# Regrouping the score tiles of the differential attention: both maps in each job, new PSUM placement and tile order

A Trainium2 kernel in raw Bass, reviewed for correctness before it was run.

## The reference

~~~python
import math
import jax
import jax.numpy as jnp
from jax import lax
import numpy as np
D_MODEL = 1024
BATCH = 1
SEQ = 512
DEPTH = 2
CHUNK = 64
Q_BLOCK = 128
MEM_LEN = 256
BRANCH_D = D_MODEL // 2
N_BRANCH = 3
CONV_D = BRANCH_D
CONV_K = 31
DIFF_HEADS = 4
DIFF_DH = D_MODEL // 16
DIFF_VD = 2 * DIFF_DH
DIFF_D = DIFF_HEADS * DIFF_VD
GMLP_D = BRANCH_D
GMLP_GROUPS = 4
GMLP_GD = GMLP_D // GMLP_GROUPS
GMLP_CHUNK = 128
N_REL_BUCKETS = 32
REL_MAX_DIST = 128
XATTN_HEADS = 4
XATTN_DH = D_MODEL // 8
XATTN_D = XATTN_HEADS * XATTN_DH
D_FF = 2816
FFN_K = 3
EPS = 1e-6
NEG_INF = -1e30
COL_A = 2 * CONV_D
COL_QK = DIFF_HEADS * 2 * DIFF_DH
COL_V = DIFF_D
COL_C = 2 * GMLP_D
COL_G = N_BRANCH * D_MODEL
IN_COLS = COL_A + 2 * COL_QK + COL_V + COL_C + COL_G
SPLITS = (COL_A, COL_A + COL_QK, COL_A + 2 * COL_QK, COL_A + 2 * COL_QK + COL_V, COL_A + 2 * COL_QK + COL_V + COL_C)
kernel_name = 'hybrid_chunk_causal_encoder'
def rms_norm(x, g):
    xf = x.astype(jnp.float32)
    y = xf * lax.rsqrt(jnp.mean(xf * xf, axis=-1, keepdims=True) + EPS)
    return (y * g.astype(jnp.float32)).astype(x.dtype)
def layer_norm(x, g, b):
    xf = x.astype(jnp.float32)
    mu = jnp.mean(xf, axis=-1, keepdims=True)
    var = jnp.mean(jnp.square(xf - mu), axis=-1, keepdims=True)
    y = (xf - mu) * lax.rsqrt(var + EPS)
    return (y * g.astype(jnp.float32) + b.astype(jnp.float32)).astype(x.dtype)
def causal_dwconv(x, w, b):
    k, c = w.shape
    y = lax.conv_general_dilated(x, w[:, None, :], window_strides=(1,), padding=((k - 1, 0),),
                                 dimension_numbers=('NWC', 'WIO', 'NWC'), feature_group_count=c)
    return y + b
def t5_bucket(rel):
    half = N_REL_BUCKETS // 2
    max_exact = half // 2
    n = jnp.abs(rel)
    log_ratio = jnp.log(jnp.maximum(n, 1).astype(jnp.float32) / max_exact) / math.log(REL_MAX_DIST / max_exact)
    large = jnp.minimum(max_exact + (log_ratio * (half - max_exact)).astype(jnp.int32), half - 1)
    return jnp.where(rel > 0, half, 0) + jnp.where(n < max_exact, n, large)
def conformer_branch(pa, conv_w, conv_b, ln_g, ln_b):
    glu = pa[..., :CONV_D] * jax.nn.sigmoid(pa[..., CONV_D:])
    c = causal_dwconv(glu, conv_w, conv_b)
    return jax.nn.silu(layer_norm(c, ln_g, ln_b))
def diff_attention_branch(pq, pk, pv, rel_bias, lam_q1, lam_k1, lam_q2, lam_k2, subln_g, lambda_init):
    b, s, _ = pq.shape
    n_blk = s // Q_BLOCK
    q = pq.reshape(b, n_blk, Q_BLOCK, DIFF_HEADS, 2, DIFF_DH).transpose(1, 0, 2, 3, 4, 5)
    k = pk.reshape(b, s, DIFF_HEADS, 2, DIFF_DH)
    v = pv.reshape(b, s, DIFF_HEADS, DIFF_VD)
    f32 = jnp.float32
    lam = (jnp.exp(jnp.sum(lam_q1.astype(f32) * lam_k1.astype(f32)))
           - jnp.exp(jnp.sum(lam_q2.astype(f32) * lam_k2.astype(f32))) + lambda_init)
    scale = DIFF_DH ** -0.5
    k_pos = jnp.arange(s)
    table = rel_bias.astype(f32)
    def one_block(args):
        q_blk, blk = args
        q_pos = blk * Q_BLOCK + jnp.arange(Q_BLOCK)
        rel = k_pos[None, :] - q_pos[:, None]
        bias = table[t5_bucket(rel)].transpose(2, 0, 1)
        visible = (k_pos[None, :] // CHUNK) <= (q_pos[:, None] // CHUNK)
        logits = jnp.einsum('bqhmd,bkhmd->bhmqk', q_blk, k).astype(f32) * scale + bias[None, :, None]
        logits = jnp.where(visible, logits, NEG_INF)
        p = jax.nn.softmax(logits, axis=-1)
        attn = p[:, :, 0] - lam * p[:, :, 1]
        return jnp.einsum('bhqk,bkhe->bqhe', attn.astype(v.dtype), v)
    o = lax.map(one_block, (q, jnp.arange(n_blk)))
    o = o.transpose(1, 0, 2, 3, 4).reshape(b, s, DIFF_HEADS, DIFF_VD)
    o = rms_norm(o, subln_g) * (1.0 - lambda_init)
    return o.reshape(b, s, DIFF_D)
def gmlp_branch(pc, ln_g, ln_b, w_s, b_s):
    b, s, _ = pc.shape
    z = jax.nn.gelu(pc)
    u, v = z[..., :GMLP_D], z[..., GMLP_D:]
    v = layer_norm(v, ln_g, ln_b).reshape(b, s // GMLP_CHUNK, GMLP_CHUNK, GMLP_GROUPS, GMLP_GD)
    causal = jnp.tril(jnp.ones((GMLP_CHUNK, GMLP_CHUNK), dtype=w_s.dtype))
    sv = jnp.einsum('gts,bnsgc->bntgc', w_s * causal, v) + b_s.T[:, :, None]
    return u * sv.reshape(b, s, GMLP_D)
def hybrid_mixer(h, w_in, gate_b, conv_w, conv_b, conv_ln_g, conv_ln_b, rel_bias,
                 lam_q1, lam_k1, lam_q2, lam_k2, subln_g, gmlp_ln_g, gmlp_ln_b, w_s, b_s,
                 w_br, w_out, lambda_init):
    b, s, _ = h.shape
    proj = h @ w_in
    pa, pq, pk, pv, pc, pg = jnp.split(proj, SPLITS, axis=-1)
    ya = conformer_branch(pa, conv_w, conv_b, conv_ln_g, conv_ln_b)
    yb = diff_attention_branch(pq, pk, pv, rel_bias, lam_q1, lam_k1, lam_q2, lam_k2, subln_g, lambda_init)
    yc = gmlp_branch(pc, gmlp_ln_g, gmlp_ln_b, w_s, b_s)
    gates = jax.nn.sigmoid(pg.reshape(b, s, N_BRANCH, D_MODEL) + gate_b)
    merged = (gates[:, :, 0] * (ya @ w_br[0]) + gates[:, :, 1] * (yb @ w_br[1])
              + gates[:, :, 2] * (yc @ w_br[2]))
    return merged @ w_out
def mem_cross_attention(h, mem, norm_mem_g, w_xq, w_xkv, w_xo):
    b, s, _ = h.shape
    m = mem.shape[1]
    q = (h @ w_xq).reshape(b, s, XATTN_HEADS, XATTN_DH)
    kv = (rms_norm(mem, norm_mem_g) @ w_xkv).reshape(b, m, 2, XATTN_HEADS, XATTN_DH)
    k, v = kv[:, :, 0], kv[:, :, 1]
    logits = jnp.einsum('bqhd,bkhd->bhqk', q, k).astype(jnp.float32) * (XATTN_DH ** -0.5)
    p = jax.nn.softmax(logits, axis=-1)
    o = jnp.einsum('bhqk,bkhd->bqhd', p.astype(v.dtype), v).reshape(b, s, XATTN_D)
    return o @ w_xo
def conv_ffn(h, w_up, ffn_conv_w, ffn_conv_b, w_down):
    up = causal_dwconv(h @ w_up, ffn_conv_w, ffn_conv_b)
    return (jax.nn.silu(up[..., :D_FF]) * up[..., D_FF:]) @ w_down
def setup_inputs(seed: int = 0) -> dict:
    key = jax.random.key(seed)
    ks = jax.random.split(key, 40)
    f32 = jnp.float32
    def nrm(k, shape, scale):
        return jax.random.normal(k, shape, f32) * scale
    def gain(k, shape):
        return 1.0 + nrm(k, shape, 0.05)
    return {
        'x': nrm(ks[0], (BATCH, SEQ, D_MODEL), 1.0),
        'mem': nrm(ks[1], (BATCH, MEM_LEN, D_MODEL), 1.0),
        'rel_bias': nrm(ks[2], (N_REL_BUCKETS, DIFF_HEADS), 0.5),
        'norm_mix_g': gain(ks[3], (DEPTH, D_MODEL)),
        'w_in': nrm(ks[4], (DEPTH, D_MODEL, IN_COLS), D_MODEL ** -0.5),
        'gate_b': nrm(ks[5], (DEPTH, N_BRANCH, D_MODEL), 0.1),
        'conv_w': nrm(ks[6], (DEPTH, CONV_K, CONV_D), CONV_K ** -0.5),
        'conv_b': nrm(ks[7], (DEPTH, CONV_D), 0.02),
        'conv_ln_g': gain(ks[8], (DEPTH, CONV_D)),
        'conv_ln_b': nrm(ks[9], (DEPTH, CONV_D), 0.02),
        'lam_q1': nrm(ks[10], (DEPTH, DIFF_DH), 0.1),
        'lam_k1': nrm(ks[11], (DEPTH, DIFF_DH), 0.1),
        'lam_q2': nrm(ks[12], (DEPTH, DIFF_DH), 0.1),
        'lam_k2': nrm(ks[13], (DEPTH, DIFF_DH), 0.1),
        'subln_g': gain(ks[14], (DEPTH, DIFF_VD)),
        'gmlp_ln_g': gain(ks[15], (DEPTH, GMLP_D)),
        'gmlp_ln_b': nrm(ks[16], (DEPTH, GMLP_D), 0.02),
        'w_s': nrm(ks[17], (DEPTH, GMLP_GROUPS, GMLP_CHUNK, GMLP_CHUNK), GMLP_CHUNK ** -0.5),
        'b_s': gain(ks[18], (DEPTH, GMLP_GROUPS, GMLP_CHUNK)),
        'w_br': nrm(ks[19], (DEPTH, N_BRANCH, BRANCH_D, D_MODEL), BRANCH_D ** -0.5),
        'w_out': nrm(ks[20], (DEPTH, D_MODEL, D_MODEL), D_MODEL ** -0.5),
        'norm_xattn_g': gain(ks[21], (DEPTH, D_MODEL)),
        'norm_mem_g': gain(ks[22], (DEPTH, D_MODEL)),
        'w_xq': nrm(ks[23], (DEPTH, D_MODEL, XATTN_D), D_MODEL ** -0.5),
        'w_xkv': nrm(ks[24], (DEPTH, D_MODEL, 2 * XATTN_D), D_MODEL ** -0.5),
        'w_xo': nrm(ks[25], (DEPTH, XATTN_D, D_MODEL), XATTN_D ** -0.5),
        'norm_ffn_g': gain(ks[26], (DEPTH, D_MODEL)),
        'w_up': nrm(ks[27], (DEPTH, D_MODEL, 2 * D_FF), D_MODEL ** -0.5),
        'ffn_conv_w': nrm(ks[28], (DEPTH, FFN_K, 2 * D_FF), FFN_K ** -0.5),
        'ffn_conv_b': nrm(ks[29], (DEPTH, 2 * D_FF), 0.02),
        'w_down': nrm(ks[30], (DEPTH, D_FF, D_MODEL), D_FF ** -0.5),
        'norm_final_g': gain(ks[31], (D_MODEL,)),
    }
def reference(x, mem, rel_bias, norm_mix_g, w_in, gate_b, conv_w, conv_b, conv_ln_g, conv_ln_b,
              lam_q1, lam_k1, lam_q2, lam_k2, subln_g, gmlp_ln_g, gmlp_ln_b, w_s, b_s, w_br, w_out,
              norm_xattn_g, norm_mem_g, w_xq, w_xkv, w_xo, norm_ffn_g, w_up, ffn_conv_w, ffn_conv_b,
              w_down, norm_final_g):
    for l in range(DEPTH):
        lambda_init = 0.8 - 0.6 * math.exp(-0.3 * l)
        x = x + hybrid_mixer(rms_norm(x, norm_mix_g[l]), w_in[l], gate_b[l], conv_w[l], conv_b[l],
                             conv_ln_g[l], conv_ln_b[l], rel_bias, lam_q1[l], lam_k1[l], lam_q2[l], lam_k2[l],
                             subln_g[l], gmlp_ln_g[l], gmlp_ln_b[l], w_s[l], b_s[l], w_br[l], w_out[l],
                             lambda_init)
        x = x + mem_cross_attention(rms_norm(x, norm_xattn_g[l]), mem, norm_mem_g[l], w_xq[l], w_xkv[l], w_xo[l])
        x = x + conv_ffn(rms_norm(x, norm_ffn_g[l]), w_up[l], ffn_conv_w[l], ffn_conv_b[l], w_down[l])
    return rms_norm(x, norm_final_g)
_drawn_inputs = setup_inputs
def setup_inputs(seed=0):
    import zlib
    import numpy as np
    out = dict(_drawn_inputs(seed))
    spreads = {}
    factors = {'conv_b': 3.041,
     'conv_ln_b': 6.167,
     'lam_k1': 3.563,
     'gmlp_ln_g': 3.746,
     'gmlp_ln_b': 8.0,
     'norm_xattn_g': 8.0,
     'norm_mem_g': 5.744,
     'ffn_conv_b': 3.054}
    for name, (base, spread) in spreads.items():
        noise = np.random.default_rng([zlib.crc32(name.encode()), seed]).standard_normal(out[name].shape)
        drawn = base * np.exp(spread * noise) if base else spread * noise
        out[name] = jnp.asarray(drawn.astype(out[name].dtype))
    for name, factor in factors.items():
        out[name] = (out[name] * factor).astype(out[name].dtype)
    return out
~~~

## The kernel before

This version passed the check below.

Parts that the change does not touch are left out, as marked.

~~~python
import math
from contextlib import ExitStack
import numpy as np
import concourse.bass as bass
from concourse import mybir
F32 = mybir.dt.float32
F32R = mybir.dt.float32r
ALU = mybir.AluOpType
ACT = mybir.ActivationFunctionType
AX = mybir.AxisListType.X
P = 128
D, S, DEPTH, MEM = 1024, 512, 2, 256
KD = D // P
BR = 512
KB = BR // P
TB = S // P
MB = MEM // P
CONV_K = 31
PAD = CONV_K - 1
HEADS = 4
CHUNK = 64
FF = 2816
NF = FF // P
FF_GROUPS = ((0, 2), (2, 4), (6, 4), (10, 4), (14, 4), (18, 4))
UNIT = 2048
EPS = 1e-6
NEG = -1e30
NREL = S + P - 1
# ... lines 29 to 36 left out
NV = _n
def plan():
    seq = []
    u = 0
    def add(kind, arg, new_unit=True):
        nonlocal u
        if new_unit:
# ... lines 44 to 98 left out
ENTRIES = plan()
NU = ENTRIES[-1][0] + 1
NE = len(ENTRIES)
ENTRY_OF = {}
PAIR = []
PREV = []
FIRST_ON = {}
_holder = [None, None, None]
for _i, (_u, _kind, _arg) in enumerate(ENTRIES):
    ENTRY_OF[(_kind, _arg)] = _i
    _allowed = (0, 1, 2) if _u < 12 or _u > 27 else (0, 1)
    if _u in (40, 41):
        _allowed = (1,) if _u == 41 else (0, 2)
    _pair = PAIR[-1] if _kind == "g2" else min(_allowed, key=lambda n: -1 if _holder[n] is None else _holder[n])
    PREV.append(None if _kind == "g2" else _holder[_pair])
    if PREV[-1] is None and _kind != "g2":
        FIRST_ON[_i] = _pair
    PAIR.append(_pair)
    _holder[_pair] = _i
LAST_ON = list(_holder)
TOTAL = DEPTH * NU
assert NU % 2 == 0
NORM_AT = (1, 0)
BY_ACT = {"w", "v", "xk", "xv"}
LAST_UP = max(_u for _u, _kind, _ in ENTRIES if _kind == "up")
LATE = (26, 31, 41, 43, NU - 1)
POOL_TAILS = (*range(12), *range(44, 48), *range(51, NU - 4))
_kinds = {_u: _kind for _u, _kind, _ in ENTRIES}
BEFORE_EVAC = [_u for _u in range(NU) if _u < 32 and _u not in LATE]
AFTER_EVAC = [_u for _u in range(32, NU) if _u not in LATE and _kinds[_u] != "up"]
BRANCH_OF = (2, 0, 1)
CLN = 13
YB_SPLIT = {20: (0, 1), 23: (2,), 26: (3,)}
MEM_SPLIT = {28: (0, 2), 29: (4,), 30: (6,)}
ATT0 = 13
ATT = {}
for _h in range(HEADS):
    ATT.setdefault(ATT0 + 3 * _h, []).append(("A", _h))
    ATT.setdefault(ATT0 + 3 * _h + 1, []).append(("B", _h))
    ATT.setdefault(ATT0 + 3 * _h + 2, []).append(("C", _h))
for _h in range(HEADS):
    ATT.setdefault(ATT0 + 3 * _h + 3, []).insert(0, ("D", _h))
    ATT.setdefault(ATT0 + 3 * _h + 4, []).insert(0, ("E", _h))
SO = [0, 128, 384, 768]
SC_AT = [(4, 0), (4, 128), (5, 0), (6, 0)]
AO = [0, 512, 896, 1152]
AT_AT = [(4, 0), (5, 0), (6, 0), (6, 256)]
C_IN, C_OUT = (0, 1, 4, 5), (2, 3, 0, 6)
CONV_BANK = 6
_taps = [(_i + _n, _t) for _i in (0, 2) for _t in range(CONV_K) for _n in (0, 1)]
CONV_SLOT = {}
for _slot, _n in enumerate((12, 12, 12, 12, 12, 12, 12, 8, 8, 8, 8, 8)):
    CONV_SLOT[1 + _slot], _taps = _taps[:_n], _taps[_n:]
assert not _taps
def gate_at(pos, j):
    return 2 if (pos, j) == (2, 6) else 0
def gate_place(pos, j):
    return pos * 4 + j // 2
def of_unit(what, g):
    return ("unit", f"{what}{g}")
def tail_by_pool(g):
    return g >= 2 and (g - 2) % NU in POOL_TAILS
class Line:
    def __init__(self, name, sem, eng, counts):
        self.name, self.sem, self.eng, self.counts = name, sem, eng, counts
        self.n, self.part = 0, None
        self.marks = {}
    def begin(self, part):
        self.part = part
    def finish(self):
        self.counts.update(self.marks)
    def key(self, x):
        return x if isinstance(x, tuple) else (self.part, x)
    def done(self, ins, *labels):
        self.n += 1
# ... lines 174 to 176 left out
        return ins
    def own(self, independent=0):
        if self.n > independent:
            self.eng.wait_ge(self.sem, self.n - independent)
    def at(self, *labels):
        if "strict" not in self.counts:
# ... lines 183 to 194 left out
def build(nc, x_t, mem_t, units, pvec, bs, lam, w_st, rel_bias, onehot, ident_in, out, counts):
    ctx = ExitStack()
    with ctx:
        def sb(name, shape, dt=F32):
            return ctx.enter_context(nc.sbuf_tensor(name, shape, dt))
        def sem(name):
            return ctx.enter_context(nc.semaphore(name))
# ... lines 202 to 216 left out
        u_sb, vn = merged[:, 0:4, :], merged[:, 4:8, :]
        v_sb = sb("v_sb", [P, TB, BR])
        s_sb = sb("s_sb", [P, 2, 1280])
        att_t = s_sb[:, 1, :]
# ... lines 221 to 251 left out
        ps = ctx.enter_context(nc.psum_tensor("ps", [P, 8, S], F32))
        misc = ps[:, 7, :]
        mem_sums = ps[:, 5, 384:384 + MB]
        strip_dram = nc.dram_tensor("strip_dram", (HEADS, NREL + 1), F32).ap()
        bias_rows = nc.dram_tensor("bias_rows", (HEADS, P * (NREL + 1)), F32).ap()
        bias_tiles = nc.dram_tensor("bias_tiles", (HEADS, P, S), F32).ap()
        wsbs_dram = nc.dram_tensor("wsbs_dram", (DEPTH, 2, P, S), F32).ap()
        resid_dram = nc.dram_tensor("resid_dram", (P, KD, S), F32).ap()
        tensor_done, vector_done = sem("tensor_done"), sem("vector_done")
        scalar_done, gpsimd_done = sem("scalar_done"), sem("gpsimd_done")
        SEMS = {"pe": tensor_done, "dve": vector_done, "act": scalar_done, "pool": gpsimd_done}
# ... lines 263 to 280 left out
        UNIT_KINDS = {}
        for e, (u, kind, arg) in enumerate(ENTRIES):
            UNIT_KINDS.setdefault(u, []).append((e, kind, arg))
        FIRST_OF = {u: es[0][0] for u, es in UNIT_KINDS.items()}
        LAST_OF = {u: [e for e, kind, _ in es if kind != "sv"][-1] for u, es in UNIT_KINDS.items()}
# ... lines 286 to 339 left out
        def _(pool):
# ... lines 341 to 367 left out
            for l in range(DEPTH):
                line.begin(l)
                if l == 0:
                    pool.wait_ge(ws_in, 16 * 2)
                    for lay in range(DEPTH):
                        view = v_sb[:, lay, :].rearrange("p (g t) -> p g t", g=4)
                        line.done(pool.affine_select(out=view, in_=view, compare_op=ALU.is_ge, fill=0.0, base=0,
                                                     pattern=[[0, 4], [1, P]], channel_multiplier=-1), f"ws_mask{lay}")
                power("n0", rs0, ms, 4)
# ... lines 377 to 382 left out
                    if k == 7:
                        pool.wait_ge(masked_out, 16 * HEADS)
                        pool.wait_ge(wsbs_out, 16 * 2 * DEPTH)
                        pool.wait_ge(strip_out, 16)
                        pool.wait_ge(vector_done, line.at((0, "lam_dot")))
                        pool.sem_inc(gpsimd_waited, 1)
                        pool.dma_start(wsbs[:], wsbs_dram.rearrange("l a p s -> l p a s")[l]).then_inc(wsbs_in, 16)
                        for h in range(2):
                            pool.dma_start(bias_t[:, h, :], bias_tiles[h]).then_inc(bias_in[h], 16)
                    if k == 8:
                        power("g", gr, gms, 4)
                        line.own()
                        line.done(pool.tensor_tensor(gneg[:], gneg[:], gr, ALU.mult), "g_shift")
                add_squares("c", KB - 1)
                power("c", rs, ms, 4)
                for h in range(HEADS):
                    power(f"o{h}", ors, oms, 4)
                    if h < HEADS - 2:
                        pool.wait_ge(vector_done, line.at(f"neg1_{h}"))
                        pool.sem_inc(gpsimd_waited, 1)
                        pool.dma_start(bias_t[:, h % 2, :], bias_tiles[h + 2]).then_inc(bias_in[h % 2], 16)
                    if h == 1:
                        pool.wait_ge(vector_done, line.at("ya_tail3"))
                        pool.sem_inc(gpsimd_waited, 1)
                        pool.dma_start(memf, mem_t).then_inc(mem_in, 16)
                    if h == 2:
                        add_squares("mem", KD - 1, MEM)
                power("mem", rs[:, 0:MB], ms[:, 0:MB], MB)
                pool.wait_ge(vector_done, line.at("yb_tail3"))
                pool.sem_inc(gpsimd_waited, 1)
                if l:
                    pool.wait_ge(resid_out, 16 * l)
                pool.dma_start(resid[:], resid_dram if l else x_t).then_inc(resid_in, 16)
                for tag in ("r1", "r2"):
                    add_squares(tag, KD - 1)
                    power(tag, rs, ms, 4)
                for k in POOL_TAILS[12:]:
# ... lines 420 to 423 left out
        def cross_scalar(line, op, first):
            scale = float(P) ** -0.5
            def exps(h):
                for qb in range(TB):
                    bank = (4 if h % 2 == 0 else 0) + qb // 2
                    op(ex[:, h % 2, qb, :], ps[:, bank, MEM * (qb % 2):MEM * (qb % 2) + MEM], ACT.Exp,
                       (f"xexp{h}",), (f"xneg{h}",) + ((f"xT{h - 2}",) if h >= 2 else ()), scale=scale,
                       bias=mneg[:, 4 * (h % 2) + qb:4 * (h % 2) + qb + 1],
                       accum_out=sm[:, 4 * (h % 2) + qb:4 * (h % 2) + qb + 1])
            def probs(h):
                op(atx[:, h % 2, :, :], ps[:, 2:4, :], labels=(f"xat{h}",), needs=(f"xT{h}",))
# ... lines 435 to 451 left out
        def _(act):
# ... lines 453 to 481 left out
            for t in range(KD):
                first_square(0, "n0", t)
            def heads_of_x(tag, scale=1.0, src=None, tiles=range(KD), needs=()):
                for t in tiles:
                    source = tmp[:, t % 4, :] if src is None else src[:, t, :]
                    op(x_hd[:, t, :], source, labels=(f"{tag}_head{t}",), needs=(f"{tag}_src{t}",) + needs, scale=scale)
            def scaled_heads(tag, resid_tag, gains, tiles):
# ... lines 489 to 496 left out
            for l in range(DEPTH):
                line.begin(l)
                for k in range(NU):
                    if k == 41:
                        cross_scalar(line, op, True)
                    for e, kind, arg in UNIT_KINDS[k]:
                        if e == LAST_OF[k] and k in BEFORE_EVAC:
# ... lines 504 to 511 left out
                        elif kind == "u":
                            view = u_sb[:, 2 * arg:2 * arg + 2, :]
                            op(view, view, ACT.Gelu_apprx_tanh, (f"gelu_u{arg}",), (f"ev{e}",))
                        elif kind in ("w", "v"):
                            dst, f = (vn, ACT.Gelu_apprx_tanh) if kind == "w" else (v_sb, ACT.Copy)
                            for t in range(TB):
                                op(dst[:, t, 256 * arg:256 * arg + 256],
                                   ps[:, b + t // 2, 256 * (t % 2):256 * (t % 2) + 256], f, (f"ev{e}",), ("n0_rs",),
# ... lines 520 to 523 left out
                        elif kind in ("gg", "g2"):
# ... lines 525 to 527 left out
                            for i in range(2):
                                view = tmp[:, gate_at(pos, j) + i, :]
                                op(view, view, ACT.Tanh, (f"th_g{pos}_{j + i}",), (f"raw_g{pos}_{j + i}",),
                                   scale=0.5, bias=col(l, "gate_b", BRANCH_OF[pos] * KD + j + i))
                        elif kind == "xk":
                            op(kx[:, 2 * arg:2 * arg + 2, :], ps[:, b:b + 2, 0:MEM], labels=(f"ev{e}",),
                               needs=("mem_tail7",))
                        elif kind == "xv":
                            op(vx[:, :, 256 * arg:256 * arg + 256], ps[:, b:b + 2, 0:256], labels=(f"ev{e}",),
                               needs=("mem_tail7",))
                        elif kind == "up":
                            f0 = 4 * (arg % 2)
                            for i in range(2):
                                c = arg + NF * i
                                op(ft[:, f0 + i, :], tmp[:, 2 * (arg % 2) + i, :], ACT.Identity, (f"lin{arg}_{i}",),
                                   (f"up_src{arg}_{i}",) + ((f"act_tail{arg - 2}",) if arg >= 2 else ()),
                                   scale=col(l, "ffn_w", 3 * c + 2), bias=col(l, "ffn_b", c))
                            next_head(k)
                            op(ft[:, f0 + 2, :], ft[:, f0, :], ACT.Tanh, (f"th_f{arg}",), (f"conv_f{arg}_0",), scale=0.5)
                            op(ring_hd[:, arg % 8, :], ft[:, f0 + 2, :], labels=(f"act_head{arg}",),
                               needs=(f"act_src{arg}",), scale=0.5)
                        if e == LAST_OF[k] and k in AFTER_EVAC:
                            next_head(k)
                    for job, h in ATT.get(k, ()):
                        if job in "AB":
                            m = "AB".index(job)
                            for qb in range(TB):
                                view = s_sb[:, m, SO[qb]:SO[qb] + P * (qb + 1)]
                                op(view, view, ACT.Exp, (f"exp{m}_{h}",), (f"neg{m}_{h}",),
                                   bias=mneg[:, 4 * m + qb:4 * m + qb + 1], accum_out=sm[:, 4 * m + qb:4 * m + qb + 1])
                        elif job == "C":
                            for (bank, c0), o, w in (((4, 0), 0, 512), ((5, 0), 512, 384), ((6, 0), 896, 384)):
                                op(att_t[:, o:o + w], ps[:, bank, c0:c0 + w], labels=(f"att{h}",), needs=(f"C{h}",))
                        elif job == "D":
                            for qb in range(TB):
                                op(junk[:], tmp[:, 2, P * qb:P * qb + P], ACT.Square, (f"oss{h}",), (f"o_raw{h}",),
                                   accum_out=oss[:, qb:qb + 1])
                    if k == 9:
                        for t in range(TB):
                            op(vn[:, t, :], vn[:, t, :], ACT.Identity, ("vn",), ("g_shift",), scale=gr[:, t:t + 1],
                               bias=gneg[:, t:t + 1])
                    if k == CLN:
                        squares("c", lambda t: cg[:, C_OUT[t], PAD:], range(KB), lambda t: (f"c_cent{t}",))
                    if k == CLN + 2:
                        for i in range(KB):
                            z, th = sq[:, i % 2, :], cg[:, 4 if i % 2 else 1, PAD:]
                            op(z, cg[:, C_OUT[i], PAD:], ACT.Identity, (f"z{i}",),
# ... lines 575 to 617 left out
                    if k == 2 and l == 0:
                        op(ld[:], ld[:], ACT.Exp, ("lam_exp",), ("lam_dot",))
            line.finish()
        @block.vector
        def _(dve):
            line = Line("dve", vector_done, dve, counts)
            def op(fn, *labels, needs=(), plain=False, independent=0):
                line.need(SEMS, *needs)
                line.own(independent)
                if plain:
                    dve.sem_inc(vector_waited, 1)
                line.done(fn(), *labels)
            def tail_of_unit(g):
                slot = g % 2
                if g < TOTAL:
                    op(lambda: dve.tensor_tensor(w_tl[:, slot, :], raw[:, slot, :], w_hd[:, slot, :].bitcast(F32),
                                                 ALU.subtract), of_unit("tail", g),
                       needs=(of_unit("head", g),) + ((of_unit("over", g - 2),) if g >= 2 else ()))
            def tail(dst, src, head, label, needs, scale=None):
                if scale is None:
                    op(lambda: dve.tensor_tensor(dst, src, head.bitcast(F32), ALU.subtract), label, needs=needs)
                else:
                    op(lambda: dve.scalar_tensor_tensor(dst, src, scale, head.bitcast(F32), ALU.mult, ALU.subtract),
                       label, needs=needs)
            def last_sum(tag, n, width=S):
                op(lambda: dve.tensor_tensor(ssum[:, 0:width], ssum[:, 0:width], sq[:, 1, 0:width], ALU.add),
                   f"{tag}_all", needs=(f"{tag}_sum{n - 2}", f"{tag}_sq{n - 1}"))
            def mean_square(tag, dst, n, width, label=None):
                op(lambda: dve.tensor_scalar(dst[:, 0:n], misc[:, 0:n], 1.0 / width, EPS, ALU.mult, ALU.add),
                   f"{tag}_ms", needs=(f"{tag}s",))
            def first_tail(lay, t):
                op(lambda: dve.scalar_tensor_tensor(x_tl[:, t, :], resid[:, t, :], col(lay, "g_mix", t),
                                                    x_hd[:, t, :].bitcast(F32), ALU.mult, ALU.subtract),
                   (lay, f"n0_tail{t}"), needs=((lay, f"n0_head{t}"),), independent=1)
            def first_sum(lay, tag, t):
                if t:
# ... lines 654 to 657 left out
            def scaled_tails(tag, gains, tiles):
                for t in tiles:
                    op(lambda: dve.scalar_tensor_tensor(x_tl[:, t, :], resid[:, t, :], col(l, gains, t),
                                                        x_hd[:, t, :].bitcast(F32), ALU.mult, ALU.subtract),
                       f"{tag}_tail{t}", needs=(f"{tag}_head{t}",), independent=1)
            line.begin(0)
            dve.wait_ge(pvec_in, 16)
            half = UNIT // 2
            for t in range(KD):
                dve.wait_ge(x_in[t // 2], 16)
                first_tail(0, t)
                if t == 1:
                    dve.wait_ge(half_in, 16)
                    op(lambda: dve.tensor_copy(w_hd[:, 0, 0:half], raw[:, 0, 0:half]), "half_head", independent=1)
                if t == 3:
                    dve.wait_ge(weights_in[0], 16)
                    op(lambda: dve.tensor_copy(w_hd[:, 0, half:UNIT], raw[:, 0, half:UNIT]), of_unit("head", 0),
                       independent=1)
                if t == 5:
                    for i, (a, w) in enumerate(((0, S), (S, NREL - S))):
                        op(lambda: dve.tensor_copy(strip[:, a:a + w], ps[0:HEADS, 6 + i, 0:w]), "strip_copied",
                           needs=("strip_ps", "strip_clear"))
# ... lines 680 to 684 left out
            for name, w in (("gate_b", 3 * KD), ("conv_w", KB * CONV_K)):
                view = pv_all[:, :, _cols[name]:_cols[name] + w]
                op(lambda: dve.tensor_scalar(view, view, 0.5, None, ALU.mult))
            ldv = ld[:].rearrange("p (l m) -> p l m", l=DEPTH)
            def pcol(name):
# ... lines 690 to 692 left out
                lamv = bias_t[:, 0, :].rearrange("p (l m two d) -> p l m two d", l=DEPTH, m=2, two=2)
                prod = bias_t[:, 1, 0:DEPTH * 128].rearrange("p (l m d) -> p l m d", l=DEPTH, m=2)
                op(lambda: dve.tensor_tensor(prod, lamv[:, :, :, 0, :], lamv[:, :, :, 1, :], ALU.mult))
                op(lambda: dve.reduce_sum(ld[:].rearrange("p (l m) -> p l m", l=DEPTH), prod, AX), "lam_dot")
            def lambdas():
                op(lambda: dve.tensor_tensor(pcol("neg_lam"), ldv[:, :, 1], ldv[:, :, 0], ALU.subtract),
                   needs=("lam_exp",))
                op(lambda: dve.tensor_tensor(pcol("neg_lam"), pcol("neg_lam"), pcol("lam_init"), ALU.subtract))
                op(lambda: dve.tensor_tensor(pcol("sub_g"), pcol("sub_g"), pcol("lam_rest"), ALU.mult))
            def spatial_biases():
                dve.wait_ge(ws_in, 32)
                for lay in range(DEPTH):
                    for g in range(4):
                        dst = v_sb[:, DEPTH + lay, P * g:P * g + P]
                        c = _cols["gln_b"] + g
                        op(lambda: dve.scalar_tensor_tensor(dst, ps[:, 6 + lay, P * g:P * g + P], pv_all[:, lay, c:c + 1],
                                                            dst, ALU.mult, ALU.add), f"bs{lay}_{g}",
                           needs=(f"wsum{lay}",), independent=1)
            def scores(m, h):
                if m == 0:
                    dve.wait_ge(bias_in[h % 2], l * 32 + 16 * (h // 2 + 1))
                for qb in range(TB):
                    bank, c0 = SC_AT[qb]
                    w = P * (qb + 1)
                    free = (f"C{h - 1}" if m == 0 else f"D{h - 1}",) if h else ()
                    op(lambda: dve.tensor_tensor_reduce(
                        out=s_sb[:, m, SO[qb]:SO[qb] + w], in0=ps[:, bank, c0:c0 + w],
                        in1=bias_t[:, h % 2, S - w:S], scale=1.0, scalar=-3.0e38, op0=ALU.add, op1=ALU.max,
                        accum_out=mx[:, 4 * m + qb:4 * m + qb + 1]), f"sc_free{m}_{h}", needs=(f"{'AB'[m]}{h}",) + free,
                       plain=True, independent=min(qb, 1))
                op(lambda: dve.tensor_scalar(mneg[:, 4 * m:4 * m + 4], mx[:, 4 * m:4 * m + 4], -1.0, None, ALU.mult),
                   f"neg{m}_{h}")
            def combine(h):
                op(lambda: dve.reciprocal(rc[:], sm[:]), needs=(f"exp0_{h}", f"exp1_{h}"))
                op(lambda: dve.scalar_tensor_tensor(rc[:, 4:8], rc[:, 4:8], col(l, "neg_lam"), sm[:, 0:4], ALU.mult,
                                                    ALU.mult))
                for qb in range(TB):
                    w = P * (qb + 1)
                    s0, s1 = s_sb[:, 0, SO[qb]:SO[qb] + w], s_sb[:, 1, SO[qb]:SO[qb] + w]
                    op(lambda: dve.scalar_tensor_tensor(s0, s1, rc[:, 4 + qb:5 + qb], s0, ALU.mult, ALU.add),
                       f"probs{h}", independent=min(qb, 1))
            def conv_taps(taps):
                for i, t in taps:
                    acc = ps[:, CONV_BANK + i % 2, :]
                    dst = cg[:, C_OUT[i], PAD:] if t == CONV_K - 1 else acc
                    w = col(l, "conv_w", CONV_K * i + t)
                    src = cg[:, C_IN[i], t:t + S]
                    if t == 0:
                        op(lambda: dve.tensor_scalar(dst, src, w, col(l, "conv_b", i), ALU.mult, ALU.add),
                           independent=1)
                    else:
                        op(lambda: dve.scalar_tensor_tensor(dst, src, w, acc, ALU.mult, ALU.add),
                           independent=1)
            def act_tail(arg):
                tail(ring_tl[:, arg % 8, :], ft[:, 4 * (arg % 2) + 2, :], ring_hd[:, arg % 8, :], f"act_tail{arg}",
                     (f"act_head{arg}",), 0.5)
            def attention_first(k):
                for job, h in ATT.get(k, ()):
                    if job == "D":
                        for qb in range(TB):
                            a = slice(P * qb, P * qb + P)
                            op(lambda: dve.tensor_scalar(tmp[:, 2, a], misc[:, a], rc[:, qb:qb + 1], None, ALU.mult),
                               f"o_raw{h}", needs=(f"D{h}",), independent=min(qb, 1))
                    elif job == "E":
                        op(lambda: dve.tensor_scalar(q_sb[:, h, :], misc, col(l, "sub_g"), None, ALU.mult), f"ot{h}",
                           needs=(f"E{h}",))
                    elif job in "AB":
                        scores("AB".index(job), h)
            def attention_last(k):
                for job, h in ATT.get(k, ()):
                    if job == "D":
                        op(lambda: dve.tensor_scalar(oms[:], oss[:], 1.0 / P, EPS, ALU.mult, ALU.add), f"o{h}_ms",
                           needs=(f"oss{h}",))
                    if job == "B":
                        combine(h)
                for job, h in ATT.get(k, ()):
                    if job == "D":
                        for qb in range(TB):
                            view = tmp[:, 2, P * qb:P * qb + P]
                            op(lambda: dve.tensor_scalar(view, view, ors[:, qb:qb + 1], None, ALU.mult), f"on{h}",
                               needs=(f"o{h}_rs",))
            def cross_maxima(h):
                b0, c = (4 if h % 2 == 0 else 0), 4 * (h % 2)
                op(lambda: dve.tensor_reduce(mx[:, c:c + 4],
                                             ps[:, b0:b0 + 2, :].rearrange("p b (q k) -> p (b q) k", k=MEM),
                                             AX, ALU.max), needs=(f"xqk{h}",))
                op(lambda: dve.tensor_scalar(mneg[:, c:c + 4], mx[:, c:c + 4], -float(P) ** -0.5, None, ALU.mult),
                   f"xneg{h}", needs=(f"xexp{h - 2}",) if h >= 2 else ())
            def normalise(h):
                c = 4 * (h % 2)
                op(lambda: dve.reciprocal(rc[:, c:c + 4], sm[:, c:c + 4]), needs=(f"xexp{h}",))
                for qb in range(TB):
                    view = ex[:, h % 2, qb, :]
                    op(lambda: dve.tensor_scalar(view, view, rc[:, c + qb:c + qb + 1], None, ALU.mult), f"xprob{h}",
                       independent=min(qb, 1))
            def cross_vector():
                for h in range(2, HEADS):
# ... lines 790 to 793 left out
            for l in range(DEPTH):
# ... lines 795 to 800 left out
                for k in range(NU):
# ... lines 802 to 811 left out
                    for e, kind, arg in UNIT_KINDS[k]:
# ... lines 813 to 815 left out
                        if kind == "ab":
                            glu = cg[:, C_IN[arg], PAD:]
                            op(lambda: dve.tensor_tensor(tmp[:, arg % 2, :], ps[:, b + 1, :], r0[:], ALU.mult),
                               f"ab_gate{arg}", needs=(f"e{e}",))
                            op(lambda: dve.tensor_tensor(glu, ps[:, b, :], r0[:], ALU.mult), f"ev{e}", independent=1)
                            op(lambda: dve.scalar_tensor_tensor(glu, tmp[:, arg % 2, :], 1.0, glu, ALU.add, ALU.mult),
                               needs=(f"th_ab{arg}",))
                        elif kind == "u":
                            for i in range(2):
                                op(lambda: dve.tensor_tensor(u_sb[:, 2 * arg + i, :], ps[:, b + i, :], r0[:], ALU.mult),
                                   f"ev{e}", needs=(f"e{e}",), independent=i)
                        elif kind == "q":
                            if l:
                                dve.wait_ge(resid_out, 16 * l)
                            for i in range(2):
                                op(lambda: dve.scalar_tensor_tensor(q_sb[:, 2 * arg + i, :], ps[:, b + i, :], 0.125, r0[:],
                                                                    ALU.mult, ALU.mult), f"ev{e}", needs=(f"e{e}",),
                                   independent=i)
                        elif kind == "k":
                            for i in range(2):
                                op(lambda: dve.tensor_tensor(k_sb[:, 2 * arg + i, :], ps[:, b + i, :], r0[:], ALU.mult),
                                   f"ev{e}", needs=(f"e{e}",), independent=i)
                        elif kind in ("gg", "g2"):
                            pos, j = arg
# ... lines 840 to 1005 left out
        def _(pe):
# ... lines 1007 to 1037 left out
            def by_tokens(e, xh, xl, tiles, unit):
# ... lines 1039 to 1051 left out
                for t in range(tiles):
                    for kc in range(KD):
                        i = pe.matmul(place(t), xh[:, kc, P * t:P * t + P], w_tl[:, slot, 256 * kc:256 * kc + 256],
                                      start=False, stop=kc == KD - 1, skip_group_check=True)
                return i
            def product(e, kind, arg, unit, middle=None):
                slot = unit % 2
                b = banks(e)
                if PREV[e] is not None:
                    pe.wait_ge(evacuated_by(PREV[e]), line.at(f"ev{PREV[e]}"))
                elif e in FIRST_ON and l:
                    last = LAST_ON[FIRST_ON[e]]
                    pe.wait_ge(evacuated_by(last), line.at((l - 1, f"ev{last}")))
                if kind in ("w", "v"):
                    return by_tokens(e, x_hd, x_tl, TB, unit)
                if kind == "xv":
                    return by_tokens(e, m_hd, m_tl, MB, unit)
# ... lines 1069 to 1072 left out
                if kind == "xk":
                    hd, tl, width = m_hd, m_tl, MEM
                    tag = "mem" if arg == 0 else None
                elif kind == "bb":
                    hd, tl, nk = (ya_hd, ya_tl, KB) if BRANCH_OF[arg[0]] == 0 else (y_hd, y_tl, KB)
                    tag = ("yc", "ya", "yb")[arg[0]] if arg[1] == 0 else None
                    base = 0 if arg[1] % 4 == 0 else 1024
                elif kind in ("g1", "g2"):
                    tiles, step = (0,) if kind == "g1" else (1,), 128
                    base = 1024 if kind == "g1" else 0
                elif kind == "xo":
                    hd, tl, nk, step = y_hd, y_tl, KB, 512
                    base = 256 * (arg // 2 % 2)
                    tag = "yx" if arg == 0 else None
                elif kind == "dn":
                    g, j = arg
# ... lines 1089 to 1093 left out
                def block(kc, t):
                    c = base + step * kc + (P * t if len(tiles) == 2 else 0)
                    src = (first + kc) % 8 if kind == "dn" else kc
                    return slice(c, c + P), src, ps[:, b + t, 0:width]
                for kc in range(nk):
                    if tag:
# ... lines 1100 to 1110 left out
                tails_ready(unit)
                for kc in range(nk):
                    for t in tiles:
                        w, src, dst = block(kc, t)
                        i = pe.matmul(dst, w_tl[:, slot, w], hd[:, src, :], start=False, stop=kc == nk - 1)
                return i
            def spatial(e, pair_arg):
                b = banks(e)
                pe.wait_ge(evacuated_by(PREV[e]), line.at(f"ev{PREV[e]}"))
                pe.wait_ge(scalar_done, line.at("vn"))
                pe.wait_ge(wsbs_in, l * 16 + 16)
                for g in (2 * pair_arg, 2 * pair_arg + 1):
                    for n in range(TB):
                        i = pe.matmul(ps[:, b + g % 2, P * n:P * n + P], vn[:, n, P * g:P * g + P],
                                      wsbs[:, 0, P * g:P * g + P], start=True, stop=True)
                return i
            def attention(job, h):
                if job in "AB":
                    m = "AB".index(job)
                    if m:
                        pe.wait_ge(vector_done, line.at(f"sc_free0_{h}"))
                    elif h:
                        pe.wait_ge(scalar_done, line.at(f"att{h - 1}"))
                    else:
                        pe.wait_ge(vector_done, line.at(f"ev{ENTRY_OF['k', 1]}"))
                    rows = slice(64 * m, 64 * m + 64)
                    for qb in range(TB):
                        bank, c0 = SC_AT[qb]
                        i = pe.matmul(ps[:, bank, c0:c0 + P * (qb + 1)], q_sb[rows, h, P * qb:P * qb + P],
                                      k_sb[rows, h, 0:P * (qb + 1)], start=True, stop=True)
                    line.done(i, f"{job}{h}")
                elif job == "C":
                    pe.wait_ge(vector_done, line.at(f"probs{h}"))
                    for kb in range(TB):
                        bank, c0 = AT_AT[kb]
                        for qb in range(kb, TB):
                            c = c0 + P * (qb - kb)
                            s0 = SO[qb] + P * kb
                            i = pe.transpose(ps[:, bank, c:c + P], s_sb[:, 0, s0:s0 + P], ident[:])
                    line.done(i, f"C{h}")
                elif job == "D":
                    pe.wait_ge(scalar_done, line.at(f"att{h}"))
                    pe.wait_ge(vector_done, line.at(f"ot{h - 1}" if h else "c_norm3"))
                    for qb in range(TB):
                        for kb in range(qb + 1):
                            c = AO[kb] + P * (qb - kb)
# ... lines 1157 to 1159 left out
                else:
                    pe.wait_ge(vector_done, line.at(f"on{h}"))
                    for qb in range(TB):
                        i = pe.transpose(misc[:, P * qb:P * qb + P], tmp[:, 2, P * qb:P * qb + P], ident[:])
                    line.done(i, f"E{h}")
            def qk(h):
                pe.wait_ge(vector_done, line.at(f"ev{ENTRY_OF['xq', h // 2]}"))
                pe.wait_ge(scalar_done, line.at(f"xexp{h - 2}" if h >= 2 else f"ev{ENTRY_OF['xv', 1]}"))
                b0 = 4 if h % 2 == 0 else 0
                for qb in range(TB):
                    i = pe.matmul(ps[:, b0 + qb // 2, MEM * (qb % 2):MEM * (qb % 2) + MEM],
                                  qx[:, h, P * qb:P * qb + P], kx[:, h, :], start=True, stop=True)
                line.done(i, f"xqk{h}")
            def first_sums():
# ... lines 1174 to 1179 left out
            def cross():
                def flip(h):
# ... lines 1182 to 1184 left out
                    for m in range(MB):
                        for qb in range(TB):
                            i = pe.transpose(ps[:, 2 + m, P * qb:P * qb + P], ex[:, h % 2, qb, P * m:P * m + P], ident[:])
                    line.done(i, f"xT{h}")
# ... lines 1189 to 1324 left out
def kernel(**inputs):
# ... lines 1326 to 1342 left out
    for last in (False, True):
# ... lines 1344 to 1346 left out
        aps = {n: nc.dram_tensor(n, a.shape, F32, kind="ExternalInput").ap() for n, a in arrays.items()}
        out = nc.dram_tensor("out", (P, KD, S), F32, kind="ExternalOutput").ap()
# ... lines 1349 to 1353 left out
~~~

## The change

The two score maps of a head contract over 64 partitions each, on opposite halves of the PE array. The change mixes both maps in each job, so that neighbouring matmuls use different row halves and different PSUM banks and can overlap. Job A now makes the six tiles of query blocks 0 to 2, and job B makes the two 512-wide tiles of block 3. The maxima, negated maxima, exponentials, bias reloads and waits are renamed and regrouped by job.

~~~diff
--- before.py
+++ after.py
@@ -139,9 +139,11 @@
 for _h in range(HEADS):
     ATT.setdefault(ATT0 + 3 * _h + 3, []).insert(0, ("D", _h))
     ATT.setdefault(ATT0 + 3 * _h + 4, []).insert(0, ("E", _h))
 SO = [0, 128, 384, 768]
-SC_AT = [(4, 0), (4, 128), (5, 0), (6, 0)]
+SC_AT = {(0, 0): (4, 384), (0, 1): (6, 0), (0, 2): (4, 0), (0, 3): (4, 0),
+         (1, 0): (5, 384), (1, 1): (6, 256), (1, 2): (5, 0), (1, 3): (5, 0)}
+TILES_OF = {"A": ((0, 1), (1, 2), (0, 2), (1, 0), (0, 0), (1, 1)), "B": ((0, 3), (1, 3))}
 AO = [0, 512, 896, 1152]
 AT_AT = [(4, 0), (5, 0), (6, 0), (6, 256)]
 C_IN, C_OUT = (0, 1, 4, 5), (2, 3, 0, 6)
 CONV_BANK = 6
@@ -397,9 +399,9 @@
                 power("c", rs, ms, 4)
                 for h in range(HEADS):
                     power(f"o{h}", ors, oms, 4)
                     if h < HEADS - 2:
-                        pool.wait_ge(vector_done, line.at(f"neg1_{h}"))
+                        pool.wait_ge(vector_done, line.at(f"negB_{h}"))
                         pool.sem_inc(gpsimd_waited, 1)
                         pool.dma_start(bias_t[:, h % 2, :], bias_tiles[h + 2]).then_inc(bias_in[h % 2], 16)
                     if h == 1:
                         pool.wait_ge(vector_done, line.at("ya_tail3"))
@@ -549,12 +551,11 @@
                         if e == LAST_OF[k] and k in AFTER_EVAC:
                             next_head(k)
                     for job, h in ATT.get(k, ()):
                         if job in "AB":
-                            m = "AB".index(job)
-                            for qb in range(TB):
+                            for m, qb in TILES_OF[job]:
                                 view = s_sb[:, m, SO[qb]:SO[qb] + P * (qb + 1)]
-                                op(view, view, ACT.Exp, (f"exp{m}_{h}",), (f"neg{m}_{h}",),
+                                op(view, view, ACT.Exp, (f"exp{job}_{h}",), (f"neg{job}_{h}",),
                                    bias=mneg[:, 4 * m + qb:4 * m + qb + 1], accum_out=sm[:, 4 * m + qb:4 * m + qb + 1])
                         elif job == "C":
                             for (bank, c0), o, w in (((4, 0), 0, 512), ((5, 0), 512, 384), ((6, 0), 896, 384)):
                                 op(att_t[:, o:o + w], ps[:, bank, c0:c0 + w], labels=(f"att{h}",), needs=(f"C{h}",))
@@ -707,24 +708,26 @@
                         c = _cols["gln_b"] + g
                         op(lambda: dve.scalar_tensor_tensor(dst, ps[:, 6 + lay, P * g:P * g + P], pv_all[:, lay, c:c + 1],
                                                             dst, ALU.mult, ALU.add), f"bs{lay}_{g}",
                            needs=(f"wsum{lay}",), independent=1)
-            def scores(m, h):
-                if m == 0:
+            def scores(job, h):
+                if job == "A":
                     dve.wait_ge(bias_in[h % 2], l * 32 + 16 * (h // 2 + 1))
-                for qb in range(TB):
-                    bank, c0 = SC_AT[qb]
+                for n, (m, qb) in enumerate(TILES_OF[job]):
+                    bank, c0 = SC_AT[m, qb]
                     w = P * (qb + 1)
-                    free = (f"C{h - 1}" if m == 0 else f"D{h - 1}",) if h else ()
+                    free = (f"C{h - 1}", f"D{h - 1}") if h else ()
                     op(lambda: dve.tensor_tensor_reduce(
                         out=s_sb[:, m, SO[qb]:SO[qb] + w], in0=ps[:, bank, c0:c0 + w],
                         in1=bias_t[:, h % 2, S - w:S], scale=1.0, scalar=-3.0e38, op0=ALU.add, op1=ALU.max,
-                        accum_out=mx[:, 4 * m + qb:4 * m + qb + 1]), f"sc_free{m}_{h}", needs=(f"{'AB'[m]}{h}",) + free,
-                       plain=True, independent=min(qb, 1))
-                op(lambda: dve.tensor_scalar(mneg[:, 4 * m:4 * m + 4], mx[:, 4 * m:4 * m + 4], -1.0, None, ALU.mult),
-                   f"neg{m}_{h}")
+                        accum_out=mx[:, 4 * m + qb:4 * m + qb + 1]), f"sc_free{job}_{h}", needs=(f"{job}{h}",) + free,
+                       plain=True, independent=min(n, 1))
+                part = slice(0, 3) if job == "A" else slice(3, 4)
+                op(lambda: dve.tensor_scalar(mneg.rearrange("p (m q) -> p m q", q=4)[:, :, part],
+                                             mx.rearrange("p (m q) -> p m q", q=4)[:, :, part], -1.0, None, ALU.mult),
+                   f"neg{job}_{h}")
             def combine(h):
-                op(lambda: dve.reciprocal(rc[:], sm[:]), needs=(f"exp0_{h}", f"exp1_{h}"))
+                op(lambda: dve.reciprocal(rc[:], sm[:]), needs=(f"expA_{h}", f"expB_{h}"))
                 op(lambda: dve.scalar_tensor_tensor(rc[:, 4:8], rc[:, 4:8], col(l, "neg_lam"), sm[:, 0:4], ALU.mult,
                                                     ALU.mult))
                 for qb in range(TB):
                     w = P * (qb + 1)
@@ -756,9 +759,9 @@
                     elif job == "E":
                         op(lambda: dve.tensor_scalar(q_sb[:, h, :], misc, col(l, "sub_g"), None, ALU.mult), f"ot{h}",
                            needs=(f"E{h}",))
                     elif job in "AB":
-                        scores("AB".index(job), h)
+                        scores(job, h)
             def attention_last(k):
                 for job, h in ATT.get(k, ()):
                     if job == "D":
                         op(lambda: dve.tensor_scalar(oms[:], oss[:], 1.0 / P, EPS, ALU.mult, ALU.add), f"o{h}_ms",
@@ -1125,18 +1128,17 @@
                                       wsbs[:, 0, P * g:P * g + P], start=True, stop=True)
                 return i
             def attention(job, h):
                 if job in "AB":
-                    m = "AB".index(job)
-                    if m:
-                        pe.wait_ge(vector_done, line.at(f"sc_free0_{h}"))
+                    if job == "B":
+                        pe.wait_ge(vector_done, line.at(f"sc_freeA_{h}"))
                     elif h:
                         pe.wait_ge(scalar_done, line.at(f"att{h - 1}"))
                     else:
                         pe.wait_ge(vector_done, line.at(f"ev{ENTRY_OF['k', 1]}"))
-                    rows = slice(64 * m, 64 * m + 64)
-                    for qb in range(TB):
-                        bank, c0 = SC_AT[qb]
+                    for m, qb in TILES_OF[job]:
+                        bank, c0 = SC_AT[m, qb]
+                        rows = slice(64 * m, 64 * m + 64)
                         i = pe.matmul(ps[:, bank, c0:c0 + P * (qb + 1)], q_sb[rows, h, P * qb:P * qb + P],
                                       k_sb[rows, h, 0:P * (qb + 1)], start=True, stop=True)
                     line.done(i, f"{job}{h}")
                 elif job == "C":
~~~

## The check

The check is the build for the chip, then a run in the instruction-level simulator with its race detector on. The run must end, and the outputs must be finite and agree with the reference within bounds. The ways it can end:

A. it passes
B. a data race: two accesses to the same memory (SBUF, PSUM or DRAM) that nothing orders, a PSUM bank conflict among them
C. a semaphore race: a wait that different increments can meet, or an increment or clear that is not ordered with a wait and can change what the wait sees
D. deadlock or hang: instructions wait on each other for ever, whether the build finds the cycle, the simulator stops, or the run times out
E. NaN or inf turns up in an output or on the way
F. wrong values: finite, but they differ from the reference by more than the check allows
G. a read of memory that was never written or still holds another tile's data, or an access out of bounds
H. the build refuses the kernel: no space, an operand or instruction that the hardware rules do not allow, or a check of the builder such as low-precision accumulation
I. the chip stops the program with an error

## The review, before the run

**PSUM columns.** Job A places (0,2) at bank 4 columns 0–383 and (0,0) at 384–511. It places (1,2) and (1,0) the same way in bank 5, and (0,1) and (1,1) at 0–255 and 256–511 of bank 6. No two tiles overlap and none crosses a bank. Job B fills bank 4 with (0,3) and bank 5 with (1,3). Every score matmul is `start=True, stop=True`, so clearing written-bits across a bank harms no open sum.

**PSUM reuse.** B waits for `sc_freeA_{h}`, whose last mark belongs to the sixth vector read. A for h>0 waits for `att{h-1}`, after ScalarE has emptied banks 4–6. C waits for `probs{h}`, which follows every score read on VectorE. A0 keeps its old `ev` wait and touches the same three banks as before.

**Row halves sharing a bank.** The Trainium skill's PSUM page says that different row tiles writing one bank together collide. Bank 6 gets (0,1) from rows 0–63 and (1,1) from rows 64–127. Between them, (0,2) and (0,0) reuse rows 0–63, and matmuls start in order. Hence (0,1) has left the array before (1,1) begins. Other neighbours of opposite halves use different banks, including (0,3) and (1,3).

**`mem_sums`.** This is the least trustworthy place in the layout. `ps[:, 5, 384:384 + MB]` lay in columns the old scores never used; (1,0) and (1,3) now write there. Its matmul and read are not shown. On the pool queue, `add_squares("mem", ...)` follows `power("o2")`, which needs `o2_ms` from the end of vector slot 22. A3 has already been read by then, in `attention_first(22)`. B3 is read in `attention_first(23)`. Trouble needs `mem_all` squeezed between the end of slot 22 and B3's reads. If `mem_all` comes after B3's reads, the memory matmul cannot overwrite unread scores, and B3 cannot overwrite the sums. The later placement is likelier, since mem heads begin at slot 28 and `power("mem")` follows `power("o3")`.

**SBUF scores.** A now writes both maps, so `free` asks for both `C{h-1}` (reader of map 0) and `D{h-1}` (reader of `att_t`, which aliases map 1). PE issues D before A in the same slot, and VectorE already needs D for `o_raw` before `scores`. No cycle is added. While ScalarE exponentiates A's tiles, B writes only columns 768–1279 of each map, which are disjoint.

**Statistics.** A's six tiles are exactly q=0..2 for both m, so `negA` reads no unwritten `mx`; `negB` covers columns 3 and 7. `negB` may run while ScalarE reads bias columns 0–2 and 4–6. The elements are disjoint, though a detector using bounding ranges would see 3–7 meet 4–6. The next head's `negA` follows `combine`, which waits for `expA` and `expB`.

**Own-engine order.** `independent=min(n, 1)` makes the first tile wait fully; later ones skip only their predecessor, whose `s_sb` and `mx` outputs are disjoint. The negation waits for all.

**Counts.** There were 4+4 `plain` operations per head and there are now 6+2, so `vector_waited` still rises by eight. Vector completions also stay at ten per head. `bias_t` reload waits for `negB_{h}`, after all eight reads. The bias input counts do not change.

**Labels and build.** All visible uses of the old names are converted; a leftover in omitted lines would stop the build. `mneg.rearrange` and `mx.rearrange` lack the `[:]` seen in `ld[:].rearrange`. This works if they are views or if handles carry the method; their definitions are omitted.

**Numerics.** The bias slice, width, row half, softmax maximum and sum columns per tile are unchanged.

Chances: A 65%, B 12%, C 2%, D 3%, E 2%, F 6%, G 2%, H 7%, I 1%.

Forecast: A

## The result

The version failed with a data race.

~~~text
PsumBankConflict: PSUM bank conflict (core 0): PE WRITE(ps) and the earlier PE WRITE(ps) both use PSUM bank 6, partitions 0-31, and nothing orders them: the earlier instruction is PE instruction #910 and engine PE is only synchronized with PE instructions through #892. PSUM collision: two Tensor Engine matmuls from different row tiles (stationary operands at SBUF partitions 0 and 64, tiling mode 64x128) write the same PSUM bank quadrant (partitions 0-127 and 0-127) without ordering. The PE array runs different row tiles of one tiling mode concurrently; on trn2 this is NRT error 1004 (PSUM_COLLISION) at 4 or more fp32 columns per matmul and silently wrong sums at 1-2 columns. Order the two with a semaphore wait, or put them on different banks. (neuron-cc's scheduler fences such pairs, in a pass concourse does not run; Tile serializes the accesses to each PSUM bank.)
Prior Instruction I-9076 :  PE Matmult wait:S[vector_done]>=181 out=[dt.float32@ps_set+3072:[[4096, 128], [1, 256]]] in=[dt.float32@resid_set+2048:[[4096, 64], [1, 256]], dt.float32@resid_set+128:[[4096, 64], [1, 128]]] start_tensor_calc=True stop_tensor_calc=True tile_size=(64, 128) tile_position=(0, 0) 
Current Instruction I-9081 :  PE Matmult out=[dt.float32@ps_set+3328:[[4096, 128], [1, 256]]] in=[dt.float32@resid_set+264192:[[4096, 64], [1, 256]], dt.float32@resid_set+262272:[[4096, 64], [1, 128]]] start_tensor_calc=True stop_tensor_calc=True tile_size=(64, 128) tile_position=(64, 0)  update:S[tensor_done]++1
~~~

## The repair

A later version passed the same check. Against the failing version:

~~~diff
--- before.py
+++ after.py
@@ -1132,20 +1132,24 @@
                     if job == "B":
                         pe.wait_ge(vector_done, line.at(f"sc_freeA_{h}"))
                     elif h:
                         pe.wait_ge(scalar_done, line.at(f"att{h - 1}"))
                     else:
                         pe.wait_ge(vector_done, line.at(f"ev{ENTRY_OF['k', 1]}"))
                     for m, qb in TILES_OF[job]:
                         bank, c0 = SC_AT[m, qb]
                         rows = slice(64 * m, 64 * m + 64)
+                        if (m, qb) == (1, 1):
+                            pe.wait_ge(tensor_done, line.at(f"A_first{h}"))
                         i = pe.matmul(ps[:, bank, c0:c0 + P * (qb + 1)], q_sb[rows, h, P * qb:P * qb + P],
                                       k_sb[rows, h, 0:P * (qb + 1)], start=True, stop=True)
+                        if (m, qb) == (0, 1):
+                            line.done(i, f"A_first{h}")
                     line.done(i, f"{job}{h}")
                 elif job == "C":
                     pe.wait_ge(vector_done, line.at(f"probs{h}"))
                     for kb in range(TB):
                         bank, c0 = AT_AT[kb]
                         for qb in range(kb, TB):
                             c = c0 + P * (qb - kb)
                             s0 = SO[qb] + P * kb
                             i = pe.transpose(ps[:, bank, c:c + P], s_sb[:, 0, s0:s0 + P], ident[:])
~~~

## Why

**What changed on bank 6.** The old job for one map used a single row half: `rows = slice(64 * m, 64 * m + 64)` was set once per job. PE entered the second map only after `line.at(f"sc_free0_{h}")`, a wait on VectorE having read the first map's tiles. Between the two score jobs of a head, the row halves therefore had a semaphore wait between their writes to a bank.

The change puts both maps in one job. `SC_AT` gives `(0, 1): (6, 0)` and `(1, 1): (6, 256)`, so bank 6 receives one tile from each half. `TILES_OF["A"]` issues (0,1) first and (1,1) sixth. The loop has no wait between them; the only semaphore update of the job, `line.done(i, f"{job}{h}")`, comes after the last tile.

**How the message matches.** Bank 6 starts at fp32 column 6·512 = 3072, the offset of the prior write, with width 256. The current write is at 3072 + 256 = 3328, also 256 wide. The input offsets differ by 262144 = 64·4096, which is 64 partitions. The tile positions are (0, 0) and (64, 0). The instruction names differ by five, as the first and sixth tiles of the list should.

The prior instruction carries the wait on `vector_done`. The current one carries no wait and the final `tensor_done` increment. The offset 128 of the stationary operand fits `P * qb` with qb = 1 and h = 0, if `q_sb` starts where `resid_set` does; that declaration is in omitted lines.

The columns are disjoint, but the rule goes by bank and quadrant. Each output covers all 128 partitions, so every quadrant is shared. PE knew of its own completions only through #892, and the earlier write was #910.

**Other tiles.** Bank 4 in job A takes only map 0, and bank 5 only map 1. Job B keeps that split and waits for `sc_freeA_{h}` first. The pair in bank 6 is the only mixture inside a job.

**The repair.** `line.done(i, f"A_first{h}")` puts an increment on (0,1) itself. `pe.wait_ge(tensor_done, line.at(f"A_first{h}"))` holds (1,1) until that increment has come. An increment attached to a matmul fires when it completes, so the bank is free of the first row tile when the second starts. This is a real ordering between the two accesses, for every head, and the check then passed. The two `if` lines only select the tiles; job B holds neither tile and is unaffected. Every added line belongs to the cure.

The repair does not touch the tile order, the column placement, the renamed labels, the split negation or the reuse of bank 5 columns 384 and up, where `mem_sums` lies. All of these passed unaltered once the wait was there. The mixing of both maps in one job and the placement of (0,1) and (1,1) in bank 6 are what made the wait necessary; the labels, the negation and the bank 5 columns had no part in this failure.

**Not settled.** The evidence does not show whether the two matmuls would in fact overlap. Four matmuls lie between them, two of them on the first row half. The layer is not given by the message, and the cost of the added wait was not shown.

## On a chip

The Trainium skill's PSUM page says that different row tiles may not write one bank at the same time, and reports error 1004 at four or more fp32 columns per matmul; these have 256. Nothing shown settles whether this pair overlaps on silicon: (0,2) and (0,0) use the first row half in between, so the collision may not occur in practice, but no semaphore wait orders the two; that would rest on start order and timing.

## The review in hindsight

The review found the fault and argued it away, then forecast A. Under "Row halves sharing a bank" it named the rule, bank 6 and the very pair (0,1) and (1,1). The step that went wrong is: "Hence (0,1) has left the array before (1,1) begins."

That took reuse of rows 0–63 by (0,2) and (0,0), together with matmuls starting in order, as an ordering of PSUM writes. Starting in order is no completion signal, and the engine page describes one matmul's drain overlapping the next one's fill. The timing may well hold on a chip, but the check asks for something that orders the two, with PSUM bank conflicts included.

The printed loop answers that at once: no `wait_ge` stands inside `for m, qb in TILES_OF[job]`, and the only `line.done` comes after it. The old code showed the contrast, since a wait on `sc_free0_{h}` separated the two halves.

The place named as least trustworthy, `mem_sums`, passed unchanged in the repaired version. The checks of the statistics, counts and job B's banks agree with that pass.

## What to carry to other kernels

When matmuls contracting over different row halves are mixed in one stream, list for each PSUM bank which row tiles write it, even at disjoint columns. If two different row tiles of one tiling mode share a bank and quadrant, look between them for an explicit drain or for a semaphore wait that follows, directly or through another engine, from the completion of the first matmul. Issue order and intervening matmuls are not that ordering. Two ways to meet this one rule are to keep each bank to one row tile or to add the wait; accesses to the bank by other engines still have to be checked.
